# A change to a kernel

A Trainium2 kernel in raw Bass. Each change is traced through the code before it is run; then its result is given, and at the end why.

## The inputs

From the reference program:

~~~python
D_MODEL = 1024
BATCH = 1
SEQ = 256
DEPTH = 2
N_A_LAYERS = (DEPTH + 1) // 2
N_B_LAYERS = DEPTH // 2
DIFF_HEAD_DIM = 64
DIFF_V_DIM = 2 * DIFF_HEAD_DIM
DIFF_HEADS = D_MODEL // DIFF_V_DIM
MOBA_HEAD_DIM = 64
MOBA_HEADS = D_MODEL // MOBA_HEAD_DIM
MOBA_BLOCK = 256
MOBA_TOPK = 3
D_FF = 4 * D_MODEL
REL_BUCKETS = 32
REL_MAX_DIST = 128
REL_HEADS = 2 * DIFF_HEADS
Q_BLOCK = 128
DEEPNORM_ALPHA = (2 * DEPTH) ** 0.25
DEEPNORM_BETA = (8 * DEPTH) ** -0.25
LN_EPS = 1e-5
DEPTH_2 = 1
EPS = 1e-6
NEG_INF = -1e30
FORCE_SCORE = 1e9
ROPE_THETA = 500000.0
A_HEADS = 8
A_KV_HEADS = 2
A_HEAD_DIM = 64
A_ROPE_DIM = A_HEAD_DIM // 4
CMP_LEN = 32
CMP_STRIDE = 16
CMP_HIDDEN = 256
SLC_LEN = 64
SLC_TOPK = 16
WINDOW = 512
A_WIDTH = A_HEADS * A_HEAD_DIM
A_KV_WIDTH = A_KV_HEADS * A_HEAD_DIM
B_HEADS = 8
Q_LORA = 256
KV_LORA = 128
B_NOPE = 64
B_ROPE = 32
B_V = 64
B_QK = B_NOPE + B_ROPE
B_WIDTH = B_HEADS * B_V
MIX_WIDTH = A_WIDTH + B_WIDTH
IN_WIDTH = sum(IN_SIZES)
P_HEADS = 8
def setup_inputs(seed=0):
    out = dict(first_inputs(seed))
    for name, value in second_inputs(seed + 1).items():
        if name != "x":
            out[name + "_2"] = value
    return out
def setup_inputs(seed=0):
    import zlib
    import numpy as np
    out = dict(_drawn_inputs(seed))
    spreads = {}
    factors = {'lam_a': 8.0,
     'subln_a': 8.0,
     'norm1_gain_2': 3.508,
     'nsa_q_gain_2': 8.0,
     'nsa_kc_gain_2': 8.0,
     'nsa_ks_gain_2': 8.0,
     'nsa_kw_gain_2': 8.0,
     'mla_q_lora_gain_2': 8.0,
     'mla_kv_lora_gain_2': 6.851,
     'mla_q_gain_2': 8.0,
     'mla_k_gain_2': 8.0,
     'out_gain_a_2': 5.706,
     'out_gain_b_2': 5.029,
     'norm2_gain_2': 8.0,
     'peer_w_q_2': 5.319,
     'peer_sub_keys_2': 5.234,
     'peer_u_2': 5.833,
     'peer_v_2': 5.228}
    for name, (base, spread) in spreads.items():
        noise = np.random.default_rng([zlib.crc32(name.encode()), seed]).standard_normal(out[name].shape)
        drawn = base * np.exp(spread * noise) if base else spread * noise
        out[name] = __import__('jax').numpy.asarray(drawn.astype(out[name].dtype))
    for name, factor in factors.items():
        out[name] = (out[name] * factor).astype(out[name].dtype)
    return out
~~~

## The kernel

This version passes the check below. Parts that the changes do not touch are left out, as marked.

~~~python
from contextlib import ExitStack, contextmanager
import math
import numpy as np
import concourse.bass as bass
from concourse import mybir
F32 = mybir.dt.float32
F32R = mybir.dt.float32r
U32 = mybir.dt.uint32
I32 = mybir.dt.int32
ALU = mybir.AluOpType
ACT = mybir.ActivationFunctionType
X = mybir.AxisListType.X
P = 128
D = 1024
S = 256
NT = S // P
NB = D // P
HALF = 512
HEADS = 16
HD = 64
DFF = 4 * D
N_CHUNK = DFF // 256
ALPHA = 4 ** 0.25
# ... lines 24 to 54 left out
def shape_constants():
# ... lines 56 to 59 left out
    seen = end[None, :] <= t[:, None]
    cmp_mask = np.full((P, 2, NT, 2, N_CMP), BIG)
    for g in range(2):
        for tile in range(NT):
            cmp_mask[:, g, tile, g, :] = np.where(seen[tile * P:(tile + 1) * P], 0.0, BIG)
    row_seen = seen.any(axis=1).reshape(NT, P).T
    count = np.broadcast_to(np.arange(TOPK), (P, TOPK))
# ... lines 67 to 71 left out
class Count:
    def __init__(self, engine):
        self.engine = engine
        self.seen, self.trip, self.per = {}, None, {}
    def skip(self, name, n=1):
        self.seen[name] = self.seen.get(name, 0) + n
    def take(self, name, n=1):
        self.skip(name, n)
        return self.seen[name] if self.trip is None else self.trip * self.per[name] + self.seen[name]
    @contextmanager
    def loop(self, trips, **per):
        before = dict(self.seen)
# ... lines 84 to 87 left out
        for name in self.seen:
            taken = self.seen[name] - before.get(name, 0)
            assert taken == per.get(name, 0), (name, taken)
            self.seen[name] += taken * (trips - 1)
# ... lines 92 to 97 left out
def build(nc, T, out):
    with ExitStack() as ctx:
        sems = {}
        def sem(name):
            if name not in sems:
                sems[name] = ctx.enter_context(nc.semaphore(name))
            return sems[name]
# ... lines 105 to 114 left out
        with ExitStack() as over:
# ... lines 116 to 118 left out
            act_low = split("act_low", [P, 2, HALF])
            act_sq = split("act_sq", [P, 2, HALF], F32)
# ... lines 121 to 124 left out
            act_high = split("act_high", [P, 2, HALF])
# ... lines 126 to 147 left out
        act = sb("act", [P, 2, HALF])
        relu = sb("relu", [P, 2, HALF])
# ... lines 150 to 161 left out
        tmp = av[:, HEADS * 384:HEADS * 384 + 2048].rearrange("p (t d) -> p t d", t=NT)
        bucket_sb = tmp[0:33, 0, 0:384]
        relb_sb = tmp[0:33, 0, 384:400]
        bias_rows = tmp[0:HEADS, 0, 512:896]
# ... lines 166 to 170 left out
        lam_in, lam_prod = tmp[:, 1, 0:256], tmp[:, 1, 256:320]
        lam_sum, lam_exp = piece(2), piece(3)
        part_sum, neg_mean, var_eps, rstd = piece(4), piece(2), piece(2), piece(2)
# ... lines 174 to 185 left out
        gates = piece(24 * NT)
# ... lines 187 to 254 left out
        ps = [ctx.enter_context(nc.psum_tensor(f"ps{i}", [P, HALF], F32)) for i in range(8)]
        def rows(w, j, n=2):
            return w[j * n * P:(j + 1) * n * P, :].rearrange("(c p) n -> p c n", p=P)
        def cols(w, at, n=256):
# ... lines 259 to 266 left out
        def _(sp):
# ... lines 268 to 325 left out
            count.skip("mlp_done")
# ... lines 327 to 362 left out
            for k in range(2):
                half = slice(k * HALF, (k + 1) * HALF)
# ... lines 365 to 368 left out
        def _(pe):
# ... lines 370 to 401 left out
            def values():
# ... lines 403 to 416 left out
                count.skip("acc_ready", 4)
            def value_product(layer, c, k):
                last = product(ps[k][:, :], [x[:, c, (k // 2) * P:(k // 2) * P + P] for x in (hT_high, hT_low_qkv)],
                               [x[:, (k % 2) * HALF:(k % 2 + 1) * HALF] for x in v_parts[layer][c]],
# ... lines 421 to 431 left out
            def values_by_tile():
# ... lines 433 to 459 left out
                count.skip("acc_ready", 4)
            def scores(q, k, banks, rows_of=lambda m: slice(64 * m, 64 * m + 64)):
# ... lines 462 to 468 left out
                    pe.wait_ge(sem("probs_ready"), count.take("probs_ready", 2))
# ... lines 470 to 513 left out
            def split_natural():
                for j in range(4):
# ... lines 516 to 519 left out
                    for n, (cc, k) in enumerate(order):
# ... lines 521 to 525 left out
                        cut = slice(cc * D + (k % 2) * HALF, cc * D + (k % 2 + 1) * HALF)
# ... lines 527 to 545 left out
            def down_product(b, fb, k, first=False, final=False):
                at = fb * S + (k // 2) * P
                cut = slice((k % 2) * HALF, (k % 2 + 1) * HALF)
# ... lines 549 to 619 left out
            def add_experts(t, ks, final=False):
                for k in ks:
                    pe.wait_ge(sem("diag_ready"), count.take("diag_ready"))
                    for n in range(2):
                        last = pe.matmul(ps[2 * t + n][:, :], diag[:, k % N_DIAG, :],
                                         slots[k][:, D + n * HALF:D + (n + 1) * HALF],
# ... lines 626 to 656 left out
            def first_tile(half, t):
                return slice(half * S + t * P, half * S + t * P + P)
# ... lines 659 to 675 left out
            def out_product(k, c):
                t = k // 2
                cut = slice((k % 2) * HALF, (k % 2 + 1) * HALF)
# ... lines 679 to 756 left out
            def hybrid_attention():
                def in_product(c, k):
                    a = (k % 4) * HALF
                    z = min(a + HALF, C_END)
# ... lines 761 to 804 left out
                count.skip("qk0_landed", 16 * 8)
                count.skip("qk1_landed", 16 * 8)
                landed("qk0")
                for t in range(NT):
                    for n, (a, z) in enumerate(((0, HALF), (HALF, 768))):
# ... lines 810 to 815 left out
                for t in range(NT):
                    for n in range(2):
                        last = pe.matmul(ps[2 * t + n][:, :], loraT[:, 2, t * P:(t + 1) * P],
                                         w_ukv[:, n * HALF:(n + 1) * HALF], start=True, stop=True)
                    last.then_inc(sem("a_side_done"), 1)
                count.skip("a_side_done", 4)
# ... lines 822 to 846 left out
                for c in range(NB):
                    for t in range(NT):
                        cols = slice((c % 2) * S + t * P, (c % 2) * S + t * P + P)
                        if c < 4:
                            last = pe.transpose(ps[c // 2][:, cols], nat[:, t, c * P:c * P + P], ident)
                        else:
                            key = nat[:, t, HALF + (c - 4) * HD:HALF + (c - 3) * HD]
# ... lines 854 to 886 left out
                pe.wait_ge(sem("c_out"), count.take("c_out", 2))
# ... lines 888 to 922 left out
        def _(sc):
            count = Count(sc)
            def take_turned():
                for c in range(2, 4):
                    sc.wait_ge(sem("turned_a"), count.take("turned_a"))
                    sc.activation(hT[:, 2 * c:2 * c + 2, :], ps[4 + c][:, :].rearrange("p (c s) -> p c s", c=2), ACT.Copy)\
                        .then_inc(sem("hT_a"), 1)
            def take_tile(t):
                for c in range(2, 4):
                    sc.wait_ge(sem("turned_a"), count.take("turned_a"))
                    sc.activation(hT[:, 2 * c:2 * c + 2, t * P:(t + 1) * P],
                                  ps[(4, 0)[t] + c][:, 0:S].rearrange("p (c s) -> p c s", c=2), ACT.Copy)\
                        .then_inc(sem("hT_a"), 1)
            def take_turned_high(reverse=False):
                for c in range(4):
# ... lines 938 to 943 left out
                    sc.activation(dst, src, ACT.Copy).then_inc(sem("hT_high"), 1)
            def split_high(slot, pair, free=None, width=2048):
# ... lines 946 to 948 left out
                for half in range(2):
                    part = slice(half * D, min((half + 1) * D, width))
                    sc.activation(w_split[pair][0][:, part], ring[:, slot, part], ACT.Copy)\
                        .then_inc(sem("w_high"), 1)
            def take_tile_high(t):
                for n in range(2):
                    sc.wait_ge(sem("turned_s"), count.take("turned_s"))
                    sc.activation(hT_high[:, 4 * n:4 * n + 4, t * P:(t + 1) * P],
                                  ps[4 + 2 * t + n][:, :].rearrange("p (c s) -> p c s", c=4), ACT.Copy)\
                        .then_inc(sem("hT_high"), 1)
            def v_high(layer, c, free=None):
                if c % 2 == 0:
                    sc.wait_ge(sem(f"raw{c // 2}_landed"), count.take(f"raw{c // 2}_landed", 16))
                if free:
                    sc.wait_ge(sem(free), count.take(free))
                sc.activation(v_parts[layer][c][0], ring[:, c // 2, (c % 2) * D:(c % 2 + 1) * D], ACT.Copy)\
                    .then_inc(sem("w_high"), 1)
            def qk_high(b, part):
                if part == 0:
                    sc.wait_ge(sem(f"qk{b}_landed"), count.take(f"qk{b}_landed", 16))
                sc.activation(qk_split[part][0][:, :], qkring[:, b, part * D:(part + 1) * D], ACT.Copy)\
                    .then_inc(sem("w_high"), 1)
            def part_sums(t):
                for k in range(2):
                    sc.wait_ge(sem("norm_due"), count.take("norm_due"))
                    at = slice(k * HALF, (k + 1) * HALF)
                    sc.activation(tmp[:, t, at], h[:, t, at], ACT.Copy, accum_out=part_sum[:, 2 * t + k:2 * t + k + 1])\
                        .then_inc(sem("part_summed"), 1)
            def centred_squares(t):
                sc.wait_ge(sem("mean_known"), count.take("mean_known"))
                sc.wait_ge(sem("part_summed"), count.seen["part_summed"])
                sc.activation(tmp[:, t, :], h[:, t, :], ACT.Square, bias=neg_mean[:, t:t + 1], accum_out=sq_sum[:, t:t + 1])\
                    .then_inc(sem("squares_summed"), 1)
            def layer_norm(meanwhile=lambda: None, by_tile=False):
                part_sums(0)
                count.skip("part_summed", 2)
                centred_squares(0)
                meanwhile()
                if by_tile:
                    take_tile_high(0)
                part_sums(1)
                count.skip("part_summed", 2)
                centred_squares(1)
            def square_sum(t):
                sc.wait_ge(sem("norm_due"), count.take("norm_due"))
                sc.activation(tmp[:, t, :], h[:, t, :], ACT.Square, accum_out=sq_sum[:, t:t + 1])\
                    .then_inc(sem("squares_summed"), 1)
            def exps(b):
                for m in range(2):
                    for t, (a, z) in enumerate(((0, P), (P, 384))):
                        sc.wait_ge(sem("sco_ready"), count.take("sco_ready"))
                        sc.activation(prob[:, b, m, a:z], sco[:, b, m, a:z], ACT.Exp, bias=peak[:, b, m, t:t + 1],
                                      scale=-1.0, accum_out=total[:, b, m, t:t + 1]).then_inc(sem("probs_ready"), 1)
            def take_probT():
                sc.wait_ge(sem("probT_a_turned"), count.take("probT_a_turned"))
                sc.activation(probT[:, 1, :], ps[3][:, 0:384], ACT.Copy).then_inc(sem("probT_a"), 1)
            def take_projection(b, part):
                sc.wait_ge(sem("proj_ready"), count.take("proj_ready"))
                sc.activation(qkT[:, b, part, :], ps[4 + part][:, 0:S], ACT.Copy,
                              scale=-(HD ** -0.5) if part == 0 else 1.0).then_inc(sem("qkT_ready"), 1)
# ... lines 1009 to 1019 left out
            def attention_layer(first=False):
                if first:
                    sc.wait_ge(sem("bias_rows_ready"), count.take("bias_rows_ready"))
                    sc.activation(bias_rows, ps[0][0:HEADS, 0:384], ACT.Copy).then_inc(sem("bias_rows_set"), 1)
                    v_high(0, 0)
                    take_turned_high()
                    v_high(0, 1)
                    sc.wait_ge(sem("lam_summed"), count.take("lam_summed", 2))
                    sc.activation(lam_exp[:, 0:2], lam_sum, ACT.Exp).then_inc(sem("lam_exp"), 1)
                    v_high(0, 2)
                    v_high(0, 3)
                    for c in range(4, NB):
                        v_high(0, c, f"w{c % 2}_used")
                else:
                    v_high(1, 0)
                    v_high(1, 1)
                    layer_norm(meanwhile=lambda: v_high(1, 2), by_tile=True)
                    v_high(1, 3, "w1_used")
                    take_tile_high(1)
                    v_high(1, 4)
                    v_high(1, 5)
                    v_high(1, 6, "w1_used")
                    v_high(1, 7, "w0_used")
                for part in range(2):
                    qk_high(0, part)
                count.skip("acc_ready", 2)
                for k in range(2):
                    sc.wait_ge(sem("acc_ready"), count.take("acc_ready"))
                    sc.activation(val[:, 1, k * HALF:(k + 1) * HALF], ps[2 + k][:, :], ACT.Copy).then_inc(sem("val_a"), 1)
                take_projection(0, 0)
                qk_high(1, 0)
                take_projection(0, 1)
                qk_high(1, 1)
                with count.loop(3, sco_ready=8, proj_ready=4, probT_a_turned=2, qk0_landed=16, qk1_landed=16):
                    attend_block(0)
                    attend_block(1)
                attend_block(0, split=False)
                attend_block(1, more=False, split=False)
            def final_split():
                sc.wait_ge(sem("raw3_landed"), count.take("raw3_landed", 16))
                for half in range(2):
                    sc.activation(final_high[half], ring[:, 3, half * D:(half + 1) * D], ACT.Copy).then_inc(sem("w_high"), 1)
            def out_and_mlp():
# ... lines 1063 to 1068 left out
                count.skip("acc_ready", 4)
                layer_norm()
                take_turned_high()
                split_high(2, 1, "w1_used")
                def step(b, more=True, first=False):
                    if first:
                        split_high(2 * b + 1, 0, "up_ready")
                    elif more:
                        split_high(2 - 2 * b, 1, "up_ready")
                    else:
                        final_split()
                        sc.wait_ge(sem("up_ready"), count.take("up_ready"))
                    sc.activation(relu[:, b, :], ps[4 + b][:, :], ACT.Relu).then_inc(sem("relu_ready"), 1)
                    sc.wait_ge(sem("relu_ready"), count.take("relu_ready"))
                    sc.activation(act_high[:, b, :], relu[:, b, :], ACT.Square).then_inc(sem("act_high"), 1)
                    if more and not first:
                        split_high(2 * b + 1, 0, "w0_used")
                step(0, first=True)
                with count.loop(N_CHUNK // 2 - 1, up_ready=2, relu_ready=2, w0_used=2, raw0_landed=16, raw1_landed=16,
                                raw2_landed=16, raw3_landed=16):
                    step(1)
                    step(0)
                step(1, more=False)
                count.skip("acc_ready", 4)
            def take_rows(t, bank):
                sc.wait_ge(sem("turned_a"), count.take("turned_a"))
                for c in range(4, NB):
                    last = sc.activation(hT_first[:, c, :] if t == 0 else hT[:, c, P:S], ps[bank][:, (c - 4) * P:(c - 3) * P],
                                         ACT.Copy, scale=gain2_turned[:, c:c + 1])
                last.then_inc(sem("hT_a"), 1)
            def first_queries(t, banks):
                for half in range(2):
                    sc.wait_ge(sem("peer_q_done"), count.take("peer_q_done"))
                    for dst, func in ((pq, ACT.Copy), (pq_sq, ACT.Square)):
                        sc.activation(dst[:, half * S + t * P:half * S + t * P + P], ps[banks[half]][:, 0:P], func)\
                            .then_inc(sem("pq_ready"), 1)
            def turned_high(n, bank):
                half, t = divmod(n, NT)
                sc.wait_ge(sem("turned_s"), count.take("turned_s"))
                sc.activation(hT_high[:, 4 * half:4 * half + 4, t * P:(t + 1) * P],
                              ps[bank][:, :].rearrange("p (c s) -> p c s", c=4), ACT.Copy).then_inc(sem("hT_high"), 1)
            def half_squares(n):
                half, t = divmod(n, NT)
                sc.wait_ge(sem("norm_due"), count.take("norm_due"))
                sc.activation(tmp[:, t, 0:HALF], nat[:, t, half * HALF:(half + 1) * HALF], ACT.Square,
                              accum_out=sq_sum[:, n:n + 1]).then_inc(sem("squares_summed"), 1)
            def out_and_first_choice():
# ... lines 1116 to 1122 left out
                sc.activation(keysT_first, ps[4][:, 0:2 * P], ACT.Copy).then_inc(sem("keysT_ready"), 1)
# ... lines 1124 to 1126 left out
                for n, bank in enumerate((4, 5, 0, 1)):
                    at = slice(2 * P + n * HALF, min(2 * P + (n + 1) * HALF, 2048))
                    sc.wait_ge(sem("keys_turned"), count.take("keys_turned"))
                    sc.activation(keysT[:, at], ps[bank][:, 0:at.stop - at.start], ACT.Copy).then_inc(sem("keysT_ready"), 1)
                square_sum(1)
                take_rows(1, 3)
                sc.activation(hT[:, :, 0:P], hT_first, ACT.Copy).then_inc(sem("keysT_ready"), 1)
                first_queries(1, (2, 3))
            def take_queries():
                for half in range(2):
                    sc.wait_ge(sem("peer_q_done"), count.take("peer_q_done"))
                    for dst, func in ((pq, ACT.Copy), (pq_sq, ACT.Square)):
                        sc.activation(dst[:, half * S:(half + 1) * S], ps[4 + half][:, 0:S], func)\
                            .then_inc(sem("pq_ready"), 1)
            def diagonals(t, ks, first=False):
                for k in ks:
                    if k >= N_DIAG or not first:
                        sc.wait_ge(sem("v_used"), count.take("v_used"))
                    sc.activation(diag[:, k % N_DIAG, :], ident, ACT.Copy, scale=weight[:, 16 * t + k:16 * t + k + 1])\
                        .then_inc(sem("diag_ready"), 1)
            def gates_of(t, scale=1.0):
                sc.wait_ge(sem("top_ready"), count.take("top_ready"))
                sc.activation(gate_w[:, 16 * t:16 * t + 16], top, ACT.Exp, bias=neg_top, scale=scale,
                              accum_out=mass[:, t:t + 1])\
# ... lines 1151 to 1172 left out
            def peer():
                gates_of(0, scale=ms_out[:, 0:1])
# ... lines 1175 to 1181 left out
            def hybrid_attention():
                sc.wait_ge(sem("reduced_ready"), count.take("reduced_ready"))
                sc.activation(trig, reduced, ACT.Sin).then_inc(sem("trig_ready"), 1)
                for k in range(4):
                    a = k * HALF
                    z = min(a + HALF, C_END)
# ... lines 1188 to 1190 left out
                    sc.activation(sq[:, 1, a:z], ps[4 + k][:, 0:z - a], ACT.Square, scale=ms_out[:, 45:46])\
                        .then_inc(sem("sq_a"), 1)
                    sc.activation(proj[:, 1, a:z], ps[4 + k][:, 0:z - a], ACT.Copy, scale=ms_out[:, 45:46])\
# ... lines 1194 to 1196 left out
                sc.activation(gates.rearrange("p (t n) -> p t n", t=NT), proj[:, :, C_GATE:C_CQ], ACT.Sigmoid)\
                    .then_inc(sem("gates_ready"), 1)
                sc.wait_ge(sem("lora_turned"), count.take("lora_turned"))
                sc.activation(loraT[:, 0:2, :], ps[1][:, :].rearrange("p (c s) -> p c s", c=2), ACT.Copy)\
                    .then_inc(sem("loraT_ready"), 1)
                sc.wait_ge(sem("lora_turned"), count.take("lora_turned"))
                sc.activation(loraT[:, 2, :], ps[2][:, 0:S], ACT.Copy).then_inc(sem("loraT_ready"), 1)
                for t in range(NT):
                    sc.wait_ge(sem("a_side_done"), count.take("a_side_done"))
                    q = mq[:, t, :, :].rearrange("p h n -> p (h n)")
                    sc.activation(q[:, 0:HALF], ps[4 + 2 * t][:, :], ACT.Copy)
                    last = sc.activation(q[:, HALF:768], ps[5 + 2 * t][:, 0:256], ACT.Copy)
# ... lines 1209 to 1211 left out
                for t in range(NT):
                    sc.wait_ge(sem("a_side_done"), count.take("a_side_done"))
                    for n in range(2):
                        kv = ps[2 * t + n][:, :].rearrange("p (h n) -> p h n", n=P)
                        sc.activation(mk[:, t, 4 * n:4 * n + 4, 0:HD], kv[:, :, 0:HD], ACT.Copy)
                        sc.activation(val[:, t, n * 256:(n + 1) * 256].rearrange("p (h n) -> p h n", n=HD),
                                      kv[:, :, HD:P], ACT.Copy)
                    last = sc.activation(mk[:, t, :, HD:QK], spread(proj[:, t, C_KR:C_END], (0, MLA_HEADS), (1, 32)), ACT.Copy)
# ... lines 1220 to 1225 left out
                sc.activation(hidden.rearrange("p a b n -> p (a b n)"), ps[4][:, P:2 * P], ACT.Copy)\
                    .then_inc(sem("hidden_ready"), 1)
                for c in range(4):
                    sc.wait_ge(sem("turned_a"), count.take("turned_a"))
                    if c < 2:
                        last = sc.activation(hT[:, 2 * c:2 * c + 2, :], ps[c][:, :].rearrange("p (c s) -> p c s", c=2),
                                             ACT.Copy)
                    else:
                        for half in range(2):
                            last = sc.activation(hT[half * HD:half * HD + HD, 2 * c:2 * c + 2, :],
                                                 ps[c][0:HD, :].rearrange("p (c s) -> p c s", c=2), ACT.Copy)
# ... lines 1237 to 1239 left out
                for half in range(2):
                    last = sc.activation(kcT[half * HD:half * HD + HD, 30 * half:30 * half + 30],
                                         ps[5][half * HD:half * HD + HD, P:P + 30], ACT.Copy)
                last.then_inc(sem("kcT_ready"), 1)
                sc.wait_ge(sem("kc_ms_ready"), count.take("kc_ms_ready"))
                for n in range(4):
                    sc.activation(v_blocks[32 * n:32 * n + 30, n * HD:(n + 1) * HD], kcv[:, HD:2 * HD], ACT.Copy)
                def take_low_rank(n, bank):
                    sc.wait_ge(sem("m_turned_a"), count.take("m_turned_a"))
                    sc.activation((mqT, mkT)[n % 2][:, 2 * (n // 2):2 * (n // 2) + 2, :],
                                  ps[bank][0:QK, :].rearrange("p (h s) -> p h s", h=2), ACT.Copy).then_inc(sem("mT_a"), 1)
                sc.wait_ge(sem("c_sco_ready"), count.take("c_sco_ready"))
                sc.activation(c_prob, c_sco, ACT.Exp, scale=-1.0).then_inc(sem("c_prob_ready"), 1)
                exps(0)
                sc.wait_ge(sem("c_turned_a"), count.take("c_turned_a"))
                sc.activation(c_probT, ps[7][:, :], ACT.Copy).then_inc(sem("c_probT_a"), 1)
# ... lines 1256 to 1268 left out
            def in_high(c, free=None):
# ... lines 1270 to 1272 left out
                for a, z in ((0, D), (D, C_END)):
                    sc.activation(w_in_pairs[w_in_place[c]][0][:, a:z], ring[:, c % 4, a:z], ACT.Copy, scale=gain1_turned[:, c:c + 1])\
                        .then_inc(sem("w_high"), 1)
            out_and_mlp()
            count.skip("w0_used")
# ... lines 1278 to 1287 left out
            count.skip("w1_used")
# ... lines 1289 to 1294 left out
        def _(po):
# ... lines 1296 to 1344 left out
            for dst, src in ((wide_gain[:, 1, 0:HALF], "out_gain_a_2"),
                             (wide_gain[:, 1, HALF:D], "out_gain_b_2"), (wide_gain[:, 2, :], "norm2_gain_2")):
# ... lines 1347 to 1389 left out
            count.skip("x_landed", 32)
            count.skip("const_landed", 16)
# ... lines 1392 to 1401 left out
            def half_rms(n):
                po.wait_ge(sem("squares_summed"), count.take("squares_summed"))
                po.tensor_scalar(ms_in[:, n:n + 1], sq_sum[:, n:n + 1], 1.0 / HALF, EPS, ALU.mult, ALU.add)\
                    .then_inc(sem("mean_ready"), 1)
                power(ms_out[:, n:n + 1], ms_in[:, n:n + 1], "mean_ready", "rms_ready")
            def row_rms(t):
# ... lines 1408 to 1412 left out
                count.skip("mean_ready")
                power(ms_out[:, 4 + t:5 + t], ms_in[:, 4 + t:5 + t], "mean_ready", "rms_ready")
            po.wait_ge(sem("c_out"), count.take("c_out", 2))
# ... lines 1416 to 1464 left out
        def _(ve):
            count = Count(ve)
            def then(ins):
                ins.then_inc(sem("v_chain"), 1)
                ve.wait_ge(sem("v_chain"), count.take("v_chain"))
# ... lines 1470 to 1479 left out
            def take_turned_low(low=hT_low, reverse=False):
                for c in range(4):
                    ve.wait_ge(sem("hT_high"), count.take("hT_high"))
                    part = slice(2 * c, 2 * c + 2)
# ... lines 1484 to 1490 left out
            def split_low(slot, pair, width=2048):
                for half in range(2):
                    ve.wait_ge(sem("w_high"), count.take("w_high"))
                    part = slice(half * D, min((half + 1) * D, width))
# ... lines 1495 to 1497 left out
            def take_tile_low(t, low=hT_low):
                for n in range(2):
                    ve.wait_ge(sem("hT_high"), count.take("hT_high"))
                    part = slice(4 * n, 4 * n + 4)
# ... lines 1502 to 1528 left out
            def differential(f, b, meanwhile=lambda: None):
                ve.wait_ge(sem("probs_ready"), count.take("probs_ready", 4))
# ... lines 1531 to 1540 left out
                for t in range(NT):
                    then(ve.tensor_tensor_reduce(tmp[:, 1, t * P:(t + 1) * P], omap[:, t, :], omap[:, t, :], 1.0, 0.0,
# ... lines 1543 to 1552 left out
                ve.wait_ge(sem("probs_ready"), count.take("probs_ready", 4))
# ... lines 1554 to 1571 left out
            def attention_layer(finish):
# ... lines 1573 to 1589 left out
                for k in range(2):
                    ve.wait_ge(sem("acc_ready"), count.take("acc_ready"))
                    ve.tensor_copy(val[:, 0, k * HALF:(k + 1) * HALF], ps[k][:, :]).then_inc(sem("val_v"), 1)
                count.skip("acc_ready", 2)
                qk_low(1, 0)
                qk_low(1, 1)
                if finish is differential:
                    ve.wait_ge(sem("rel_rows_moved"), count.take("rel_rows_moved", 32))
                for f in range(8):
                    attend_block(f, f % 2, finish, first=(f == 0), split=(f < 6))
                finish(7, 1)
            def add_out(t):
                for k in range(2):
                    ve.wait_ge(sem("acc_ready"), count.take("acc_ready"))
                    part = h[:, t, k * HALF:(k + 1) * HALF]
                    then(ve.tensor_tensor(part, part, ps[2 * t + k][:, :], ALU.add))
                    ve.sem_inc(sem("h_ready"), 1)
                ve.sem_inc(sem("norm_due"), 1)
            def residual(t, k):
                ve.wait_ge(sem("acc_ready"), count.take("acc_ready"))
                part = h[:, t, k * HALF:(k + 1) * HALF]
                ve.scalar_tensor_tensor(out=part, in0=part, scalar=ALPHA, in1=ps[2 * t + k][:, :],
                                        op0=ALU.mult, op1=ALU.add).then_inc(sem("norm_due"), 1)
            def mean(t):
                ve.wait_ge(sem("part_summed"), count.take("part_summed", 2))
                then(ve.tensor_scalar(neg_mean[:, t:t + 1], part_sum[:, 2 * t:2 * t + 1],
                                      part_sum[:, 2 * t + 1:2 * t + 2], -1.0 / D, ALU.add, ALU.mult))
                ve.sem_inc(sem("mean_known"), 1)
            def centre(s, t):
                then(ve.scalar_tensor_tensor(out=nat[:, t, :], in0=h[:, t, :], scalar=neg_mean[:, t:t + 1],
                                             in1=ln_gb[:, s, 0, :], op0=ALU.add, op1=ALU.mult))
            def scale(s, t):
                ve.wait_ge(sem("rstd_ready"), count.take("rstd_ready"))
                return ve.scalar_tensor_tensor(out=h[:, t, :], in0=nat[:, t, :], scalar=rstd[:, t:t + 1],
                                               in1=ln_gb[:, s, 1, :], op0=ALU.mult, op1=ALU.add)
            def layer_norm(s):
                if s == 0:
                    ve.wait_ge(sem("ln_landed"), count.take("ln_landed", 128))
                residual(0, 0)
                residual(0, 1)
                residual(1, 0)
                mean(0)
                residual(1, 1)
                centre(s, 0)
                mean(1)
                centre(s, 1)
                for t in range(NT):
                    scale(s, t).then_inc(sem("h_ready"), 1)
            def layer_norm_by_tile(s, meanwhile):
                residual(0, 0)
                residual(0, 1)
                mean(0)
                centre(s, 0)
                scale(s, 0).then_inc(sem("h_ready"), 1)
                residual(1, 0)
                residual(1, 1)
                for part in meanwhile:
                    part()
                mean(1)
                centre(s, 1)
                then(scale(s, 1))
                ve.sem_inc(sem("h_ready"), 1)
            def out_and_mlp(s):
                split_low(0, 0)
                split_low(1, 1)
                take_turned_low(reverse=True)
                split_low(2, 0)
                split_low(3, 1)
                split_low(0, 0)
                layer_norm(s)
                take_turned_low()
                split_low(2, 1)
                def step(b, more=True, first=False):
                    if first:
                        split_low(2 * b + 1, 0)
# ... lines 1665 to 1683 left out
            def rms_of(src, at, width, n_cols=1):
                for n in range(n_cols):
                    a = n * width
                    then(ve.tensor_tensor_reduce(tmp[:, 0, 0:width], src[:, a:a + width], src[:, a:a + width], 1.0, 0.0,
# ... lines 1688 to 1711 left out
            def angles():
                then(ve.tensor_copy(pos_f, pos_i[:, :]))
                then(ve.tensor_tensor(spread(angle, (24, 3), (1, 24)), spread(pos_f, (1, 3), (0, 24)),
                                      spread(freqs, (0, 3), (1, 24)), ALU.mult))
                for n, phase in enumerate((0.25, 0.0)):
                    then(ve.tensor_scalar(cycles[:, 72 * n:72 * n + 72], angle, 1 / (2 * math.pi), phase, ALU.mult, ALU.add))
                    then(ve.tensor_copy(reduced[:, 72 * n:72 * n + 72], angle))
                then(ve.tensor_scalar(cycles, cycles, 1.5 * 2 ** 23, None, ALU.add))
                then(ve.tensor_scalar(cycles, cycles, -1.5 * 2 ** 23, None, ALU.add))
                rest = 2 * math.pi
                for bits in (2, 10, 18, None):
                    part = rest if bits is None else math.floor(rest * 2 ** bits) / 2 ** bits
                    rest -= part
                    then(ve.scalar_tensor_tensor(out=reduced, in0=cycles, scalar=-part, in1=reduced, op0=ALU.mult,
                                                 op1=ALU.add))
                then(ve.tensor_scalar(reduced[:, 0:72], reduced[:, 0:72], math.pi / 2, None, ALU.add))
                limit = float(np.nextafter(np.float32(math.pi), np.float32(0)))
                ve.tensor_scalar(reduced, reduced, limit, -limit, ALU.min, ALU.max).then_inc(sem("reduced_ready"), 1)
            def hybrid_attention():
                for k in range(4):
                    a = k * HALF
                    z = min(a + HALF, C_END)
                    ve.wait_ge(sem("v_side_done"), count.take("v_side_done"))
                    if k == 0:
                        ve.wait_ge(sem("rms_ready"), count.take("rms_ready", 2))
                    ve.tensor_scalar(proj[:, 0, a:z], ps[k][:, 0:z - a], ms_out[:, 44:45], None, ALU.mult)\
                        .then_inc(sem("proj_v"), 1)
                    ve.wait_ge(sem("proj_v"), count.take("proj_v"))
                then(ve.tensor_tensor(sq[:, 0, C_CQ:C_KR], proj[:, 0, C_CQ:C_KR], proj[:, 0, C_CQ:C_KR], ALU.mult))
                ve.wait_ge(sem("sq_a"), count.take("sq_a", 4))
                ve.tensor_reduce(sq_sum[:, 24:26], sq[:, :, C_CQ:C_CKV], X, ALU.add)
                then(ve.tensor_reduce(sq_sum[:, 26:28], sq[:, :, C_CKV:C_KR], X, ALU.add))
                then(ve.tensor_scalar(ms_in[:, 24:26], sq_sum[:, 24:26], 1.0 / 256, EPS, ALU.mult, ALU.add))
                ve.tensor_scalar(ms_in[:, 26:28], sq_sum[:, 26:28], 1.0 / 128, EPS, ALU.mult, ALU.add)\
                    .then_inc(sem("ms_ready"), 1)
# ... lines 1747 to 1830 left out
                add_bias(0, (0, 1), lambda m: causal)
                ve.wait_ge(sem("c_prob_ready"), count.take("c_prob_ready"))
                then(ve.tensor_reduce(c_total, spread(c_prob, (32, 16), (1, 30)), X, ALU.add))
                then(ve.reciprocal(c_share, c_total))
                then(ve.tensor_tensor(spread(c_share, (8, 2), (1, 8)), spread(c_share, (8, 2), (1, 8)),
                                      spread(row_seen, (1, 2), (0, 8)), ALU.mult))
                ve.wait_ge(sem("gates_ready"), count.take("gates_ready"))
                then(ve.tensor_tensor(spread(c_share, (8, 2), (1, 8)), spread(c_share, (8, 2), (1, 8)),
                                      spread(gates, (24, 2), (3, 8)), ALU.mult))
                low_rank_scale(1, mk)
                for t in range(NT):
                    ve.wait_ge(sem("c_weighed"), count.take("c_weighed"))
                    ve.tensor_tensor(nat[:, t, 0:HALF].rearrange("p (h d) -> p h d", d=HD),
                                     ps[2 + t][:, :].rearrange("p (h d) -> p h d", d=HD),
                                     spread(c_share[:, 8 * t:8 * t + 8], (1, 8), (0, HD)), ALU.mult).then_inc(sem("c_out"), 1)
                add_bias(1, (4, 5), lambda m: causal)
                ve.wait_ge(sem("c_out"), count.take("c_out", 2))
                def share_of(u, b):
                    ve.wait_ge(sem("probs_ready"), count.take("probs_ready", 4))
                    then(ve.reciprocal(share[:, b, :, :], total[:, b, :, :]))
                    f = u % 4
                    if u < 8:
                        gate = gates[:, 3 * 2 * f + 1 + u // 4:3 * 2 * f + 2 + u // 4]
                        then(ve.tensor_tensor(share[:, b, :, :], share[:, b, :, :], spread(gate, (3, 2), (24, 2)), ALU.mult))
                def finish(u, b, tiles=range(NT)):
                    f = u % 4
                    if 0 in tiles:
                        ve.wait_ge(sem("weighed"), count.take("weighed"))
                    for m in range(2):
                        for t in tiles:
                            src = ps[6 + b][:, (2 * m + t) * HD:(2 * m + t + 1) * HD]
                            at = (0 if u < 8 else HALF) + (2 * f + m) * HD
                            dst = nat[:, t, at:at + HD]
                            if u < 8:
                                last = ve.scalar_tensor_tensor(out=dst, in0=src, scalar=share[:, b, m, t:t + 1], in1=dst,
                                                               op0=ALU.mult, op1=ALU.add)
                            else:
                                last = ve.tensor_scalar(dst, src, share[:, b, m, t:t + 1], None, ALU.mult)
                    then(last)
                def out_scale(n):
                    half, t = divmod(n, NT)
                    ve.wait_ge(sem("rms_ready"), count.take("rms_ready"))
                    part = nat[:, t, half * HALF:(half + 1) * HALF]
                    ve.scalar_tensor_tensor(out=part, in0=part, scalar=ms_out[:, n:n + 1],
                                            in1=wide_gain[:, 1, half * HALF:(half + 1) * HALF], op0=ALU.mult,
                                            op1=ALU.mult).then_inc(sem("nat_ready"), 1)
                for u in range(2, 14):
# ... lines 1878 to 1885 left out
                    if u == 9:
                        ve.sem_inc(sem("norm_due"), 2)
                def turned_low(n, bank):
                    half, t = divmod(n, NT)
                    part = (slice(4 * half, 4 * half + 4), slice(t * P, (t + 1) * P))
# ... lines 1891 to 1898 left out
                for t in range(NT):
                    finish(11, 1, (t,))
                    ve.sem_inc(sem("norm_due"), 1)
# ... lines 1902 to 1940 left out
                    ve.max(eight(half, 0), s[half]).then_inc(sem("v_chain"), 1)
                ve.wait_ge(sem("v_chain"), count.take("v_chain", 2))
# ... lines 1943 to 1945 left out
                    ve.match_replace(left[half], eight(half, 0), s[half], -3e38).then_inc(sem("v_chain"), 1)
                ve.wait_ge(sem("v_chain"), count.take("v_chain", 2))
# ... lines 1948 to 1951 left out
                    ve.max(eight(half, 1), left[half]).then_inc(sem("v_chain"), 1)
                ve.wait_ge(sem("v_chain"), count.take("v_chain", 2))
                settle()
                for half in range(2):
                    ve.max_index(eight_keys(half, 1), eight(half, 1), left[half]).then_inc(sem("v_chain"), 1)
                ve.wait_ge(sem("v_chain"), count.take("v_chain", 2))
# ... lines 1958 to 1962 left out
                ve.max(top[:, 0:8], pairs).then_inc(sem("v_chain"), 1)
                ve.wait_ge(sem("v_chain"), count.take("v_chain"))
                settle()
                ve.max_index(top_pair[:, 0:8], top[:, 0:8], pairs)
                ve.match_replace(pairs_left, top[:, 0:8], pairs, -3e38).then_inc(sem("v_chain"), 1)
                ve.wait_ge(sem("v_chain"), count.take("v_chain"))
            def next_pairs():
                settle()
                ve.max(top[:, 8:16], pairs_left).then_inc(sem("v_chain"), 1)
                ve.wait_ge(sem("v_chain"), count.take("v_chain"))
                settle()
                ve.max_index(top_pair[:, 8:16], top[:, 8:16], pairs_left).then_inc(sem("v_chain"), 1)
                ve.wait_ge(sem("v_chain"), count.take("v_chain"))
# ... lines 1976 to 1979 left out
            def pick(half):
                at = slice(16 * half, 16 * half + 16)
# ... lines 1982 to 1990 left out
            def first_names(a, side):
# ... lines 1992 to 1996 left out
                spots = [slice(16 * half + a, 16 * half + a + 8) for half in range(2)]
# ... lines 1998 to 2018 left out
                    ve.max(eight(half, 0), s[half]).then_inc(sem("v_chain"), 1)
                ve.wait_ge(sem("v_chain"), count.take("v_chain", 2))
                settle()
                ve.tensor_tensor(spread(small_pairs, (8, 8), (1, 8)), spread(best[:, 0:8], (1, 8), (0, 8)),
                                 spread(best[:, 16:24], (0, 8), (1, 8)), ALU.add).then_inc(sem("v_chain"), 1)
                for half in range(2):
                    ve.max_index(eight_keys(half, 0), eight(half, 0), s[half]).then_inc(sem("v_chain"), 1)
                ve.wait_ge(sem("v_chain"), count.take("v_chain", 3))
                settle()
                ve.max(top[:, 0:8], small_pairs).then_inc(sem("v_chain"), 1)
                ve.tensor_copy(spread(best_key_f, (16, 2), (1, 8)), spread(best_key, (16, 2), (1, 8))).then_inc(sem("v_chain"), 1)
                ve.wait_ge(sem("v_chain"), count.take("v_chain", 2))
                settle()
                ve.max_index(top_pair[:, 0:8], top[:, 0:8], small_pairs).then_inc(sem("v_chain"), 1)
                ve.wait_ge(sem("v_chain"), count.take("v_chain"))
                first_names(0, 8)
                settle()
                ve.match_replace(small_left, top[:, 0:8], small_pairs, -3e38).then_inc(sem("v_chain"), 1)
                for half in range(2):
                    ve.match_replace(left[half], eight(half, 0), s[half], -3e38).then_inc(sem("v_chain"), 1)
                ve.wait_ge(sem("v_chain"), count.take("v_chain", 3))
# ... lines 2040 to 2042 left out
                    ve.max(eight(half, 1), left[half]).then_inc(sem("v_chain"), 1)
                ve.wait_ge(sem("v_chain"), count.take("v_chain", 2))
                settle()
                for half in range(2):
                    ve.max_index(eight_keys(half, 1), eight(half, 1), left[half]).then_inc(sem("v_chain"), 1)
# ... lines 2048 to 2052 left out
                ve.wait_ge(sem("v_chain"), count.take("v_chain", 2))
                settle()
                ve.max(top[:, 8:16], pairs_left).then_inc(sem("v_chain"), 1)
                ve.wait_ge(sem("v_chain"), count.take("v_chain"))
                settle()
                ve.max_index(top_pair[:, 8:16], top[:, 8:16], pairs_left).then_inc(sem("v_chain"), 1)
                then(ve.tensor_copy(best_key_f, best_key))
                ve.wait_ge(sem("v_chain"), count.take("v_chain"))
# ... lines 2061 to 2105 left out
            def add_peer(t, n):
                for k in range(2):
                    ve.wait_ge(sem("v_used"), count.take("v_used", n if k == 0 else t))
                    part = h[:, t, k * HALF:(k + 1) * HALF]
# ... lines 2110 to 2173 left out
            ve.sem_inc(sem("norm_due"), 2)
# ... lines 2175 to 2177 left out
            for gain, scale in ((gain_q, -(HD ** -0.5)), (gain_mq, -(QK ** -0.5))):
                then(ve.tensor_scalar(gain, gain, scale, None, ALU.mult))
# ... lines 2180 to 2189 left out
    arrays.update(peer_uv=np.concatenate([peer_u, peer_v], axis=1),
                  peer_wq=np.ascontiguousarray(peer_w_q.reshape(NB, P, P_HEADS, 256).transpose(2, 1, 0, 3)
                                               .reshape(P_HEADS, P, 2048)))
# ... lines 2193 to 2195 left out
        both = np.stack([q, k]).reshape(2, NB, P, NB, P)
        return np.ascontiguousarray(both.transpose(3, 2, 0, 1, 4).reshape(NB, P, 2 * D))
    w_in_a, w_kv, w_q = arrays.pop("w_in_a")[0], arrays.pop("w_kv_shared"), arrays.pop("w_q_b")[0]
    arrays.update(v_a=by_chunk(w_in_a[:, 2 * D:]), qk_a=by_head_pair(w_in_a[:, :D], w_in_a[:, D:2 * D]),
                  v_b=by_chunk(w_kv[:, D:]), qk_b=by_head_pair(w_q, w_kv[:, :D]))
    arrays.update(const=shape_constants(), buckets=bucket_table(), freqs=rope_frequencies())
# ... lines 2202 to 2208 left out
~~~

## The check

Each version is built for the chip and then run in the instruction-level simulator with its race detector on. The run must end, and the outputs must be finite and agree with the reference within bounds. A version can fail by a data race, a semaphore race, a deadlock, NaN or inf, wrong values, a read of memory that it has not written, or a refusal by the build. The simulator fills memory that was never written with NaN and refuses most reads of bytes that still belong to an earlier tile.

## Change 1, to the kernel above

~~~diff
--- before.py
+++ after.py
@@ -1728,6 +1728,7 @@
                 limit = float(np.nextafter(np.float32(math.pi), np.float32(0)))
                 ve.tensor_scalar(reduced, reduced, limit, -limit, ALU.min, ALU.max).then_inc(sem("reduced_ready"), 1)
             def hybrid_attention():
+                gates_ps = ps[2][:, 384:384 + 24 * NT]
                 for k in range(4):
                     a = k * HALF
                     z = min(a + HALF, C_END)
@@ -1845,12 +1846,13 @@
                                      spread(c_share[:, 8 * t:8 * t + 8], (1, 8), (0, HD)), ALU.mult).then_inc(sem("c_out"), 1)
                 add_bias(1, (4, 5), lambda m: causal)
                 ve.wait_ge(sem("c_out"), count.take("c_out", 2))
+                then(ve.tensor_copy(gates_ps, gates))
                 def share_of(u, b):
                     ve.wait_ge(sem("probs_ready"), count.take("probs_ready", 4))
                     then(ve.reciprocal(share[:, b, :, :], total[:, b, :, :]))
                     f = u % 4
                     if u < 8:
-                        gate = gates[:, 3 * 2 * f + 1 + u // 4:3 * 2 * f + 2 + u // 4]
+                        gate = gates_ps[:, 3 * 2 * f + 1 + u // 4:3 * 2 * f + 2 + u // 4]
                         then(ve.tensor_tensor(share[:, b, :, :], share[:, b, :, :], spread(gate, (3, 2), (24, 2)), ALU.mult))
                 def finish(u, b, tiles=range(NT)):
                     f = u % 4
~~~

### Trace

1. Hunk 1 adds `gates_ps = ps[2][:, 384:384 + 24 * NT]`, a view of 48 fp32 columns, 384 to 431, in PSUM bank 2. Hunk 2 adds `then(ve.tensor_copy(gates_ps, gates))` after VectorE's second `c_out` wait; `then` adds one `v_chain` increment and wait. Hunk 3 makes `share_of` read the gate from `gates_ps` instead of SBUF, for u = 0 to 7.

2. Shape: `gates = piece(24 * NT)` has 48 columns, and 384 + 48 = 432 fits in 512. The last gate is f = 3, u = 7: column 3*2*3 + 1 + 1 = 20. The spread (3, 2), (24, 2) reaches 20 + 3 + 24 = 47, so it stays inside.

3. Operand rules: the copy goes from SBUF to fp32 PSUM, which VectorE may write with a 4-byte dtype. In `share_of`, `tensor_tensor` takes `share` from SBUF and `gate` from PSUM, which is one PSUM input, hence legal. The dtype of `gates` is in an omitted helper, but the output is F32 either way.

4. Is the source written before the copy? ScalarE writes `gates` by Sigmoid with `gates_ready`; VectorE executes `ve.wait_ge(sem("gates_ready"), ...)` before scaling `c_share`, ahead of the new copy. Every column that `share_of` reads is written by that copy, and `then` waits for it. That question closes.

5. Semaphore counts: `then` increments `v_chain` by 1 and takes 1 from VectorE's own Count. No other printed engine waits on `v_chain`, and later VectorE waits all shift with the same Count. Nothing here blocks.

6. Who else uses bank 2 before the copy? VectorE reads compressed outputs from `ps[2 + t][:, :]` for t = 0, 1, raising `c_out` to 2. Those reads are on VectorE itself, and the wait for 2 precedes the copy, so the old contents are finished with.

7. What does `c_out` release elsewhere? PE has `pe.wait_ge(sem("c_out"), count.take("c_out", 2))`, the handover of banks 2 and 3 back to TensorE. It becomes true at the same moment as VectorE's own wait. The new copy writes bank 2 after that handover and raises only `v_chain`, for which no printed PE line waits. PE's subsequent instructions are in omitted lines.

8. What does PE put there? `take_probT` copies `ps[3][:, 0:384]` into `probT[:, 1, :]`, so odd-map probabilities are turned into bank 3 in columns 0 to 383. The matching bank for `probT[:, 0, :]` is not printed; bank 2 is the natural partner, in view of the `c_out` handover of exactly banks 2 and 3, and the choice of column 384 fits the same 0:384 width. Disjoint columns would keep the gate bytes intact: a transpose's start flag clears bits, not data.

9. Are disjoint columns enough? The Trainium skill's PSUM page says that TensorE writing and VectorE reading or writing the same bank and quadrant at once raise a collision, including at disjoint columns, and asks for guarding by bank and quadrant. All 128 partitions are involved, so every quadrant overlaps.

10. Run u = 0: ScalarE's four `exps` raise `probs_ready` by 4. PE waits for it two at a time through `count.take("probs_ready", 2)` and may start turning once a pair is ready. VectorE waits for 4, does the reciprocal, then reads `gates_ps` in bank 2. Both are released by ScalarE, neither by the other, so PE's transposes into bank 2 and this read have no printed order. The middle trip u = 4 and the last gated trip u = 7 repeat it; u from 8 skips the gate branch.

11. Could an omitted VectorE evacuation order them? A copy of turned probabilities waits for PE and would order reads after it, but the next unit's transposes are released by `probs_ready` and by that evacuation, not by the gate read. Where `share_of` falls relative to evacuation is in omitted lines 1878 to 1885, so no complete ordering is shown. `take_low_rank` also uses full 512-column banks passed by an omitted caller; were bank 2 among them, gate columns would be overwritten too, but that is not shown.

12. Values, shapes, legality and the wait counts hold. The weak point is the placement of long-lived data in bank 2 after its handover to PE: first the copy, then eight gate reads, unordered with TensorE accesses of that bank. Since column separation does not help, a PSUM bank conflict is the expected first failure; the omitted bank assignment leaves some doubt.

Verdict before the run: it fails with a data race (chance of passing: 22 in 100).

### Result

The version failed with a data race.

~~~text
PsumBankConflict: PSUM bank conflict (core 0): PE WRITE(ps2) and the earlier DVE WRITE(ps2) both use PSUM bank 2, partitions 0-31, and nothing orders them: the earlier instruction is DVE instruction #735 and engine PE is only synchronized with DVE instructions through #726.
Prior Instruction I-6997 : DVE TensorCopy wait:S[c_out]>=2 out=[dt.float32@ps2_set+384:[[512, 128], [1, 48]]] in=[dt.float32@small_set+1682:[[1952, 128], [1, 48]]]  update:S[v_chain]++1
Current Instruction I-3006 :  PE Matmult wait:S[probs_ready]>=66 out=[dt.float32@ps2_set:[[512, 128], [1, 128]]] in=[dt.float32@const_set:[[650, 128], [1, 128]], dt.float32@prob_set:[[1536, 128], [1, 128]]] start_tensor_calc=True stop_tensor_calc=True is_transpose=True tile_size=(128, 128) tile_position=(0, 0) 
~~~

## Trying a fix

Steps 7 and 9 found it: DVE #735, the copy into ps2 columns 384 to 431, is unordered with PE's transpose at `probs_ready` 66; PE knows DVE through #726. Both staging and reads need DVE's own window: in `finish`, bank 6 + b after `weighed`, also covering step 10's reads.

~~~diff
--- before.py
+++ after.py
@@ -1729,5 +1729,4 @@
                 ve.tensor_scalar(reduced, reduced, limit, -limit, ALU.min, ALU.max).then_inc(sem("reduced_ready"), 1)
             def hybrid_attention():
-                gates_ps = ps[2][:, 384:384 + 24 * NT]
                 for k in range(4):
                     a = k * HALF
@@ -1847,16 +1846,16 @@
                 add_bias(1, (4, 5), lambda m: causal)
                 ve.wait_ge(sem("c_out"), count.take("c_out", 2))
-                then(ve.tensor_copy(gates_ps, gates))
                 def share_of(u, b):
                     ve.wait_ge(sem("probs_ready"), count.take("probs_ready", 4))
                     then(ve.reciprocal(share[:, b, :, :], total[:, b, :, :]))
-                    f = u % 4
-                    if u < 8:
-                        gate = gates_ps[:, 3 * 2 * f + 1 + u // 4:3 * 2 * f + 2 + u // 4]
-                        then(ve.tensor_tensor(share[:, b, :, :], share[:, b, :, :], spread(gate, (3, 2), (24, 2)), ALU.mult))
                 def finish(u, b, tiles=range(NT)):
                     f = u % 4
                     if 0 in tiles:
                         ve.wait_ge(sem("weighed"), count.take("weighed"))
+                    if u < 8:
+                        gates_ps = ps[6 + b][:, 384:384 + 24 * NT]
+                        then(ve.tensor_copy(gates_ps, gates))
+                        gate = gates_ps[:, 3 * 2 * f + 1 + u // 4:3 * 2 * f + 2 + u // 4]
+                        then(ve.tensor_tensor(share[:, b, :, :], share[:, b, :, :], spread(gate, (3, 2), (24, 2)), ALU.mult))
                     for m in range(2):
                         for t in tiles:
~~~

After `weighed`, VectorE already reads bank 6 + b, columns 0 to 255, so PE's next write there must already be ordered after those reads, and hence after the new copy and gate read. Columns 384 to 431 are refreshed for each gated unit, so an intervening overwrite does no harm. `then` keeps the `v_chain` counts matched. The remaining risk is omitted code that calls `finish` for part of the tiles of a gated unit, or holds live data in those columns; both seem unlikely. Chance of passing: 88 in 100.

The patched version passed the check.

The pass confirms that the reported conflict is gone and the new accesses to bank 6 + b are ordered, on the one simulated run; the patched version was not run on a chip. It cures the fault. The TensorE lines that write bank 6 + b, raise `weighed` and wait before the bank's next use are left out, so the order argued above rests on the passing run and not on printed code. The patch gives up the single long-lived copy, making eight, and the gate multiplication before `weighed`. That the reads in `share_of` raced was never reported, so moving them is not proven necessary.

## Why change 1 failed

The Trainium skill's PSUM page makes bank and quadrant the unit to guard, whichever columns are used. Before the change `gates` was read from SBUF, and the last printed VectorE reads of bank 2 before the handover were the ones that raise `c_out`. On a chip, if the two accesses overlap, `PSUM_COLLISION` is raised and by that page the colliding VectorE write is mostly dropped.

The trace in hindsight. Step 7 decided it, and step 9 supplied the rule on disjoint columns. Step 10 followed the later gate reads, which the message does not name; step 12 put the copy first.

One detail is false, without effect on the verdict: step 1 speaks of VectorE's second `c_out` wait, but VectorE has only one in print, and the message's `S[c_out]>=2` shows that its count had taken none before.

Step 8 guessed that bank 2 receives the other turned probabilities; the message confirms a transpose from `prob_set` into `ps2_set`. Step 11's doubt about unseen ordering is settled for the copy, since TensorE's synchronization stops nine instructions short of it. For the gate reads in `share_of` it stays open, because the patched version moved them together with the copy. The banks passed to `take_low_rank` are still not shown; the patched version copies the gates anew for each gated unit, so an overwrite between units would do no harm.

To carry over. When long-lived data is parked in spare columns of a PSUM bank, check that every access is ordered with every other engine's use of that bank in the same quadrants, whatever the columns, because a semaphore that has already handed the bank over does not cover a later write.
